# A change to a kernel

A Trainium2 kernel in raw Bass. Each change is traced through the code before it is run; then its result is given, and at the end why.

## The inputs

From the reference program:

~~~python
D_MODEL = 1024
BATCH = 1
SEQ = 1024
DEPTH = 1
CHUNK = 64
POOL_WIDTH = 1024
POOL_WINDOWS = (2, 4, 8, 16)
POOL_GROUPS = len(POOL_WINDOWS)
POOL_GROUP_WIDTH = POOL_WIDTH // POOL_GROUPS
HGRN_WIDTH = 1024
HGRN_EXPAND = 128
HGRN_HEADS = HGRN_WIDTH // HGRN_EXPAND
HGRN_HEAD_V = HGRN_WIDTH // HGRN_HEADS
MIX_WIDTH = POOL_WIDTH + HGRN_WIDTH
IN_WIDTH = 2 * POOL_WIDTH + 4 * HGRN_WIDTH
EPS = 1e-6
MIX_WIDTH_2 = D_MODEL
HEAD_DIM = 64
ATTN_WIDTH = MIX_WIDTH_2 // 2
ATTN_HEADS = ATTN_WIDTH // HEAD_DIM
SGU_WIDTH = MIX_WIDTH_2 - ATTN_WIDTH
SGU_GROUP_DIM = 64
SGU_GROUPS = SGU_WIDTH // SGU_GROUP_DIM
SGU_CHUNK = 128
DILATED_PATTERNS = ((128, 1), (512, 4), (2048, 16))
BLOCK_Q = 128
ROPE_THETA = 500000.0
ROT_DIM = HEAD_DIM // 4
ROT_HALF = ROT_DIM // 2
D_FF = ((8 * D_MODEL // 3 + 255) // 256) * 256
IN_PROJ_WIDTH = 3 * ATTN_WIDTH + 2 * SGU_WIDTH
RMS_EPS = 1e-6
LN_EPS = 1e-5
_drawn_inputs = setup_inputs
def setup_inputs(seed=0):
    out = dict(first_inputs(seed))
    for name, value in second_inputs(seed + 1).items():
        if name != "x":
            out[name + "_2"] = value
    return out
def setup_inputs(seed=0):
    import zlib
    import numpy as np
    out = dict(_drawn_inputs(seed))
    spreads = {}
    factors = {'ada_b': 3.178,
     'pool_scale': 12.975,
     'hgrn_norm_w': 10.055,
     'sgu_ln_gain_2': 6.401,
     'sgu_ln_bias_2': 35.819}
    for name, (base, spread) in spreads.items():
        noise = np.random.default_rng([zlib.crc32(name.encode()), seed]).standard_normal(out[name].shape)
        drawn = base * np.exp(spread * noise) if base else spread * noise
        out[name] = __import__('jax').numpy.asarray(drawn.astype(out[name].dtype))
    for name, factor in factors.items():
        out[name] = (out[name] * factor).astype(out[name].dtype)
    return out
~~~

## The kernel

This version passes the check below. Parts that the changes do not touch are left out, as marked.

~~~python
import math
from contextlib import ExitStack
import numpy as np
import concourse.bass as bass
import concourse.mybir as mybir
F32 = mybir.dt.float32
F32R = mybir.dt.float32r
I32 = mybir.dt.int32
ACT = mybir.ActivationFunctionType
ALU = mybir.AluOpType
AX = mybir.AxisListType
P = 128
D = 1024
S = 1024
KT = D // P
NT = S // P
HALF = 512
PAGE = 1024
HEADS = 8
SPANS = [64, 32, 16, 8, 4]
BASE = 4
NL = len(SPANS)
POOL_WINDOWS = (2, 4, 8, 16)
GROUPS = 4
# ... lines 25 to 34 left out
EPS = 1e-6
# ... lines 36 to 41 left out
NEG = -1e30
VEC = [("ada_b", 24), ("norm_pre_w", 8), ("pool_scale", 8), ("hgrn_lower_bounds", 8),
       ("hgrn_norm_w", 1), ("pre_mix_norm_2", 8), ("attn_out_norm_2", 4), ("sgu_out_norm_2", 4),
       ("pre_ffn_norm_2", 8), ("sgu_b_spatial_2", 8)]
VROW, VROWS = {}, 0
# ... lines 47 to 55 left out
RAW = 4
# ... lines 57 to 63 left out
BANK_OF = {name: b for b, name in enumerate(FIRST_PRODUCTS)}
# ... lines 65 to 88 left out
T_GROUPS = OJ // 2
# ... lines 90 to 92 left out
S0_BASE, SPAT_BASE, FREQ_BASE = 4 * T_GROUPS, 64 * T_GROUPS, 64 * T_GROUPS
# ... lines 94 to 114 left out
TASKS = 11
SPAN_TASK = [4, 5, 7, 8, 9]
SPAN_BANK = [6, 7, 6, 7, 6]
TASK_BASE, TASK_U, TASK_O, TASK_MS = 3, 6, 10, 11
C_U, C_G, C_Q, C_F, C_V, C_GH = 0, 8, 16, 24, 32, 40
IN2_BLOCKS = [0, 4, 1, 2, 3]
B_IQ, B_IK, B_IV, B_IU, B_IVS = [IN2_BLOCKS.index(_b) for _b in range(5)]
# ... lines 122 to 131 stand in the diff
def program(nc, ap):
    ctx = ExitStack()
    with ctx:
        def sb(name, shape, dt=F32):
            return ctx.enter_context(nc.sbuf_tensor(name, shape, dt))
        def sem(name):
            return ctx.enter_context(nc.semaphore(name))
        h_hi = sb("h_hi", [P, KT, S], F32R)
        h_hi_at = nc.sbuf_base - KT * S * 4
        h_lo = sb("h_lo", [P, KT, S], F32R)
        h_lo_at = nc.sbuf_base - KT * S * 4
        w_raw = sb("w_raw", [P, RAW, 1024])
        w_raw_at = nc.sbuf_base - RAW * 1024 * 4
        w_hi = sb("w_hi", [P, 2, 1024], F32R)
        w_hi_at = nc.sbuf_base - 2 * 1024 * 4
        w_lo = sb("w_lo", [P, 2, 1024], F32R)
        w_lo_at = nc.sbuf_base - 2 * 1024 * 4
        arena = sb("arena", [P, 27 * PAGE])
        arena_at = nc.sbuf_base - 27 * PAGE * 4
        ident = sb("ident", [P, P])
        ones = sb("ones", [P, P])
        cols = sb("cols", [P, VROWS])
        lvl_mask = sb("lvl_mask", [P, P + NL * 64], I32)
        st = sb("st", [P, 160])
        psum = ctx.enter_context(nc.psum_tensor("psum", [P, 8, HALF], F32))
        def rounded_pages(name, i, n):
            return nc.alloc_sbuf_tensor_at(name, [P, n * PAGE], F32R, offset=arena_at + i * PAGE * 4)
# ... lines 159 to 162 left out
        def page(i, n=1):
            return arena[:, i * PAGE:(i + n) * PAGE]
        def tiles(i, n=NT):
            return page(i, n).rearrange("p (t c) -> p t c", c=PAGE)
        def two_banks(slot):
            return psum[:, 2 * slot:2 * slot + 2, :].rearrange("p b n -> p (b n)")
        def half_bank(n, half):
            return 0 if n == 1 and half == 0 else 4
        def col(name, i=0, n=1):
            return cols[:, VROW[name] + i:VROW[name] + i + n]
        silu_c = st[:, 0:8]
        c_col = silu_c
        mod = st[:, 8:24]
        mul_a = st[:, 24:32]
        lb = st[:, 32:40]
        one_lb = st[:, 40:48]
        lb_tmp = st[:, 48:56]
        ss = st[:, 56:72]
        ms = st[:, 72:80]
        rstd = st[:, 80:88]
# ... lines 183 to 190 left out
        rstd_pair = [st[:, 152 + 4 * i:156 + 4 * i] for i in range(2)]
# ... lines 192 to 201 stand in the diff
        B_SIG, B_K, B_B, B_Q, B_QE, B_VT, B_V, B_KDT, B_KD, B_ATT = range(16, 26)
        B_SQ = 7
        B_S, B_D, B_K4, B_Q4 = 2, (3, 4, 5), 6, 1
        U_PAGES = [(16, 21), (17, 18)]
# ... lines 206 to 211 stand in the diff
        XR = tiles(0)
        XO = tiles(8)
# ... lines 214 to 217 left out
        spare_lo = nc.alloc_sbuf_tensor_at("spare_lo", [P, KT * S], F32, offset=h_lo_at).rearrange("p (k c) -> p k c", c=S)
# ... lines 219 to 228 left out
        for name, at in (("B22", w_hi_at), ("B21", w_lo_at)):
# ... lines 230 to 290 left out
        x_mid = [nc.dram_tensor(f"x_mid{i}", [NT, P, D], F32, kind="Internal").ap() for i in range(2)]
# ... lines 292 to 294 left out
        raw_in = [sem(f"raw_in{i}") for i in range(RAW)]
        w_rounded, w_ready, w_used = sem("w_rounded"), sem("w_ready"), sem("w_used")
# ... lines 297 to 310 stand in the diff
                                                    sem("lf_done"), sem("b_done"))
        eb_done, end_done, dk_done, ek_done, kdec_done, qe_done = (
            sem("eb_done"), sem("end_done"), sem("dk_done"), sem("ek_done"), sem("kdec_done"), sem("qe_done"))
        d_done, e_done, lvl_done, task_full = sem("d_done"), sem("e_done"), sem("lvl_done"), sem("task_full")
        d4_ref, d4_done, e4_done, kq4_done, base_done, att_zero = (
            sem("d4_ref"), sem("d4_done"), sem("e4_done"), sem("kq4_done"), sem("base_done"), sem("att_zero"))
# ... lines 317 to 319 left out
        pu_done, pgs_done, pg_done, win_step, pd_done, pm_full, pmix_done, pw_in, rc_in = (
            sem("pu_done"), sem("pgs_done"), sem("pg_done"), sem("win_step"), sem("pd_done"), sem("pm_full"),
            sem("pmix_done"), sem("pw_in"), sem("rc_in"))
# ... lines 323 to 325 left out
        in2_free, in2_full, lnrow_in, spat_in, bias_in, freq_in = (
# ... lines 327 to 339 left out
        silu_a_done, silu_b_done, act_a_done, act_b_done = (sem("silu_a_done"), sem("silu_b_done"), sem("act_a_done"),
# ... lines 341 to 357 stand in the diff
            q, turn = O_LANDED[name]
            s_, base = ob_in[q + (j // 4 if name != "B21" else 0)]
            return s_, base + (32 * turn if name != "B21" else 64)
# ... lines 361 to 363 left out
        w_in_fm, gate_fm, up_fm = fm(ap["w_in"]), fm(ap["w_gate_2"]), fm(ap["w_up_2"])
# ... lines 365 to 367 left out
        down_b = ap["w_down_2"][0].rearrange("(j e p) (n c) -> e n p j c", e=2, p=P, c=HALF)
# ... lines 369 to 379 stand in the diff
                src = ap[name]
                src = src[0] if len(src.shape) > 2 else src
                if name == "sgu_b_spatial_2":
# ... lines 383 to 407 stand in the diff
                    load(s, slot_fm(s), w_in_fm[h + (C_F, C_GH, C_V, C_Q)[s]])
# ... lines 409 to 412 left out
            def store_t(h):
                sp.wait_ge(tw_done, 4 * h + 4)
# ... lines 415 to 422 stand in the diff
                load_head(h)
                store_t(h - 2)
                load_t(h - 1)
            load_head(T_GROUPS + 1, range(1))
            store_t(T_GROUPS - 1)
# ... lines 428 to 437 stand in the diff
                sp.dma_start(ob[name][:, j:j + 2, :], src[:, j:j + 2, :]).then_inc(ob_in[q][0], 16)
            sp.wait_ge(w_used, U_OUT)
# ... lines 440 to 566 left out
        def _(pool):
            unit_scale = ones[:].rearrange("p (a n) -> p a n", a=1).to_broadcast([P, KT, P])
            def split(u, s, landed, after, by_act=0):
                c = s % 2
                raw = w_raw[:, s, :]
                pool.wait_ge(raw_in[s], landed)
                if after is not None:
# ... lines 574 to 585 stand in the diff
                else:
# ... lines 587 to 737 left out
        def _(pe):
# ... lines 739 to 746 left out
            def fm_half(c, out, half):
                for k in range(KT):
                    mm = fm_k(c, out[:, half * HALF:(half + 1) * HALF], k, half)
                return mm
# ... lines 751 to 775 left out
            def transpose_half(n, half, ks, src=None):
                for k in ks:
                    i = T_BASE[n] + KT * (1 - half) + k
                    if i - T_BASE[n] >= 4:
                        taken(i - 3)
                    for a in range(4):
                        t = 4 * half + a
                        mm = pe.transpose(psum[:, half_bank(n, half) + k % 4, a * P:(a + 1) * P], (Y if src is None else src)[:, t, k * P:(k + 1) * P], ident[:])
                    mm.then_inc(tr_full, 1)
            def fm_half_staged(n, half, c, out, src=None):
                first = T_BASE[n] + KT * (1 - half)
                o = out[:, half * HALF:(half + 1) * HALF]
                for k in range(KT):
                    if k < 4:
                        transpose_half(n, half, [k + 4], src)
                    taken(first + k + 1)
                    mm = fm_k(c, o, k, half)
# ... lines 793 to 810 stand in the diff
                fm_unit(j % 2, out).then_inc(w_used, 1)
            def blocks128(x, i):
                return x[:, i * P:(i + 1) * P]
            def task_t0(h):
                pe.wait_ge(vt_done, h + 1)
                if not (type(h) is int and h == 0):
# ... lines 817 to 867 left out
            def head(h, z):
# ... lines 869 to 886 left out
                z(3, 0)
# ... lines 888 to 914 stand in the diff
                if half:
                    mm.then_inc(w_used, 1)
            head(0, lambda j, half: z_half(1, j, half))
            with pe.Fori(2, HEADS) as it:
# ... lines 919 to 927 left out
            def pool_mix(g):
                pe.wait_ge(pd_done, 2 * g + 2)
                pe.wait_ge(pw_in, 32)
                gr = G_ORDER[g]
                pw = page(PW[gr // 2])[:, (gr % 2) * HALF:(gr % 2 + 1) * HALF].rearrange("p (c d) -> p c d", c=2)
                for dt in range(2):
                    if g:
# ... lines 935 to 940 stand in the diff
                                           page(U_PAGES[g % 2][c])[:, half * HALF:(half + 1) * HALF],
                                           start=(c == 0), stop=(c == 1))
                    mm.then_inc(pm_full, 1)
            def pool_half(j, half):
                if half == 0:
                    pool_slot(0, j)
                    pe.wait_ge(w_ready, U_POOL + j + 1)
                mm = fm_half(j % 2, two_banks(j % 2), half)
                if half:
                    mm.then_inc(w_used, 1)
            head(HEADS - 1, pool_half)
            for g in range(1, GROUPS):
                for j in range(4):
# ... lines 954 to 959 stand in the diff
# ... lines 960 to 962 left out
                pe.matmul(o, ah[:, at], bh, start=(j == 0), stop=False)
                pe.matmul(o, ah[:, at], bl, start=False, stop=False)
                return pe.matmul(o, al[:, at], bh, start=False, stop=(j == OJ - 1))
# ... lines 966 to 1232 left out
        def _(act):
# ... lines 1234 to 1240 stand in the diff
            def root(m):
                act.wait_ge(ms_done, m + 1)
                A(ms, ms, ACT.Sqrt).then_inc(sqrt_done, 1)
            def take_hi(n, mul=None, order=range(KT)):
                for a, k in enumerate(order):
                    act.wait_ge(tr_full, T_BASE[n] + a + 1)
                    src = two_banks(T_SLOTS[n][a % len(T_SLOTS[n])])
                    if mul is None:
                        copy(h_hi[:, k, :], src).then_inc(hi_done, 1)
                    else:
                        A(h_hi[:, k, :], src, ACT.Identity, scale=mul(k)).then_inc(hi_done, 1)
            def take_hi_half(n, half, mul):
                for k in range(KT):
# ... lines 1254 to 1281 stand in the diff
                A(page(B_D[j % 3]), page(B_D[j % 3]), ACT.Exp).then_inc(e_done, 1)
            def base_exp(h):
                act.wait_ge(d4_done, h + 1)
                A(page(B_K4), page(B_Q4), ACT.Exp, scale=-1.0).then_inc(e4_done, 1)
                A(page(B_Q4), page(B_Q4), ACT.Exp).then_inc(e4_done, 1)
            def front(it, z0):
                act.wait_ge(w_used, z0 + 1)
# ... lines 1289 to 1291 left out
            def gate_sig(it):
                act.wait_ge(w_used, 4 * it + 2)
# ... lines 1294 to 1297 left out
            def decays(it):
                act.wait_ge(b_done, it + 1)
# ... lines 1300 to 1313 stand in the diff
                span_exp(h, 1)
                if not (type(h) is int and h == 0):
                    o_squares(h - 1)
                act.wait_ge(b_done, h + 1)
                A(qe, bB, ACT.Exp).then_inc(eb_done, 1)
            def take_vk(h):
                act.wait_ge(task_full, TASKS * h + 1)
# ... lines 1321 to 1323 left out
            def o_squares(h):
                act.wait_ge(task_full, TASKS * h + TASK_O)
                A(page(B_SQ), two_banks(3), ACT.Square).then_inc(sq_done, 1)
            def o_norm(h):
                act.wait_ge(task_full, TASKS * h + TASK_MS)
                A(page(B_SQ), two_banks(2), ACT.Ln, scale=1.0 / P, bias=EPS).then_inc(ln_done, 1)
                act.wait_ge(ln_done, h + 1)
                A(page(B_SQ), page(B_SQ), ACT.Exp, scale=-0.5).then_inc(rs_done, 1)
            def mix_slot(it):
# ... lines 1333 to 1341 stand in the diff
                begin(h)
                front(it, 4 * it)
                if not (type(it) is int and it == 1):
# ... lines 1345 to 1712 left out
        def _(dve):
            TT, TS, STT = dve.tensor_tensor, dve.tensor_scalar, dve.scalar_tensor_tensor
# ... lines 1715 to 1720 left out
            def stats(m, src, width, eps):
                mean_square(src, width, eps)
                invert(m)
            def take_lo(n, mul=None, order=range(KT)):
                for a, k in enumerate(order):
# ... lines 1726 to 1730 left out
                    else:
                        STT(h_lo[:, k, :], src, mul(k), hi, ALU.mult, ALU.subtract).then_inc(lo_done, 1)
            def take_lo_half(n, half, mul):
                for k in range(KT):
                    dve.wait_ge(hi_done, T_BASE[n] + KT * (1 - half) + k + 1)
                    at = h_hi[:, k, half * HALF:(half + 1) * HALF].bitcast(F32)
                    STT(h_lo[:, k, half * HALF:(half + 1) * HALF], psum[:, half_bank(n, half) + k % 4, :], mul(k), at,
# ... lines 1738 to 1748 stand in the diff
                dve.wait_ge(lb_step, 3)
# ... lines 1750 to 1795 stand in the diff
                dve.wait_ge(gsig_done, it + 1)
                m = arena[:, bass.ds((MIX + 8 + it) * PAGE, PAGE)]
                TT(m, m, two_banks(1), ALU.mult).then_inc(g_done, 1)
            def gate_f(it):
                dve.wait_ge(sig_done, it + 1)
                dve.wait_ge(lb_step, 5)
# ... lines 1802 to 1905 left out
            def back_3(h):
                dve.wait_ge(rs_done, h + 1)
                t1 = page(B_SQ)
                STT(t1, two_banks(3), col("hgrn_norm_w"), t1, ALU.mult, ALU.mult).then_inc(o1_done, 1)
                dve.wait_ge(o1_done, h + 1)
                dve.wait_ge(g_done, h + 1)
                m = arena[:, bass.ds((MIX + 8 + h) * PAGE, PAGE)]
# ... lines 1913 to 1922 stand in the diff
            def step(it):
                def next_f():
                    gate_f(it)
                    decay_sums(it)
                spans(it - 1, lambda: gate_g(it), next_f)
                decayed_keys(it)
            for it in range(1, HEADS):
# ... lines 1930 to 1939 left out
            def window(g, c):
# ... lines 1941 to 1943 left out
                for a in range(G_ORDER[g] + 1):
                    dst = page((S_A, S_B)[a % 2])
# ... lines 1946 to 1953 left out
                STT(u[:, w:S], src[:, w:S], 1.0 / w, u[:, w:S], ALU.mult, ALU.subtract).then_inc(pd_done, 1)
                dve.wait_ge(pd_done, 2 * g + c + 1)
            def pool_out(g):
                for dt in range(2):
                    dve.wait_ge(pm_full, 2 * g + dt + 1)
# ... lines 1959 to 1964 stand in the diff
# ... lines 1965 to 1968 left out
            for g in range(1, GROUPS):
                for c in range(2):
# ... lines 1971 to 1976 stand in the diff
                    name = ("B11", "B21")[k // 4]
                    dve.wait_ge(hi_done, T_BASE[4] + k + 1)
                    STT(x_lo[name][:, k % 4, :], psum[:, 4 + k % 4, :], mul(k), x_hi[name][:, k % 4, :].bitcast(F32),
                        ALU.mult, ALU.subtract).then_inc(lo_done, 1)
# ... lines 1981 to 2533 left out
    bias = np.where(n > 0, np.log(np.maximum(n, 1)), NEG).astype(np.float32)
# ... lines 2535 to 2562 left out
~~~

## The check

Each version is built for the chip and then run in the instruction-level simulator with its race detector on. The run must end, and the outputs must be finite and agree with the reference within bounds. A version can fail by a data race, a semaphore race, a deadlock, NaN or inf, wrong values, a read of memory that it has not written, or a refusal by the build. The simulator fills memory that was never written with NaN and refuses most reads of bytes that still belong to an earlier tile.

## Change 1, to the kernel above

~~~diff
--- before.py
+++ after.py
@@ -122,10 +122,15 @@
 N_SGU, N_SGU_SQ, N_SGU_NORM = 8, 17, 28
 T_ORDER = [4, 5, 6, 7, 0, 1, 2, 3]
 PAIRS = [T_ORDER[2 * _r:2 * _r + 2] for _r in range(NT // 2)]
-M_NORM, M_LN, M_SGU, M_ATT = 0, 7, 8, 9
-M_RES = [1, 10, 16]
+M_NORM, M_LN, M_SGU, M_ATT = (0, 1), 8, 9, 10
+M_RES = [2, 11, 17]
 T_BASE = [0, 2 * KT, 4 * KT, 5 * KT, 6 * KT]
 T_END = 8 * KT
+X_BANKS = 7
+CHUNK_BUFS = 4
+GATE_PARTS = 2 * KT + 2
+def x_turn(half, k):
+    return KT * (1 - half) + k
 T_SLOTS = {2: [2, 3, 1]}
 Q_ORDER = [4, 5, 6, 7, 0, 1, 2, 3]
 Q_SLOT = {4: 2, 5: 0, 6: 1, 7: 2, 0: 3, 1: 2, 2: 3, 3: 2}
@@ -192,10 +197,12 @@
         den_ = page(26)[:, 0:AH * NT]
         X0 = 0
         ADA = 8
-        ACC = 17
-        GATE_W = [9, 10, 11, 12, 13, 14, 15, 24]
-        JUNK0, JUNK1 = 20, 21
-        ADAB = 22
+        ACC = 26
+        GATE_W = 25
+        VECS, SQUARES = 20, 21
+        WHOLE = [20, 21]
+        FIRST_HI, FIRST_LO = 22, 24
+        FIRST_RAW = 18
         GATE_ROW = 26
         NPOST = 25
         MIX = 0
@@ -206,6 +213,13 @@
         S_A, S_B = 22, 24
         PW = [23, 19]
         RC = 20
+        chunk_w = lambda c: page(ADA + 2 * (c % CHUNK_BUFS), 2).rearrange("p (k c) -> p k c", c=2 * P)
+        chunk_acc = lambda c: page(ACC)[:, 2 * P * (c % 4):2 * P * (c % 4 + 1)]
+        first_hi, first_lo = rounded_pages("first_hi", FIRST_HI, 2), rounded_pages("first_lo", FIRST_LO, 2)
+        first_hi, first_lo = [x.rearrange("p (u c) -> p u c", c=PAGE) for x in (first_hi, first_lo)]
+        first_raw = page(FIRST_RAW, 2).rearrange("p (u c) -> p u c", c=PAGE)
+        gate_part = [page(GATE_W)[:, h * HALF:(h + 1) * HALF] for h in range(2)]
+        acc_mm = psum[:, X_BANKS, P:P + 2 * KT]
         gate_row = page(GATE_ROW)
         mixp = [page(MIX + i) for i in range(16)]
         Y = tiles(16)
@@ -297,14 +311,13 @@
         c_in, const_in, vec_in, pos_in, row_in = sem("c_in"), sem("const_in"), sem("vec_in"), sem("pos_in"), sem("row_in")
         x_in = [sem(f"x_in{t}") for t in range(NT)]
         ada_in = [sem(f"ada_in{i}") for i in range(4)]
-        gate_in, gate_acc = sem("gate_in"), sem("gate_acc")
-        ones_set, vec_t, cols_done = sem("ones_set"), sem("vec_t"), sem("cols_done")
-        silu_done, ada_acc, mod_mm, mod_done = sem("silu_done"), sem("ada_acc"), sem("mod_mm"), sem("mod_done")
-        lb_step, lb_exp = sem("lb_step"), sem("lb_exp")
+        gate_in, gate_acc = [sem(f"gate_in{h}") for h in range(2)], sem("gate_acc")
+        ones_set, silu_done, ada_acc, mod_mm, mod_done = (sem("ones_set"), sem("silu_done"), sem("ada_acc"),
+                                                          sem("mod_mm"), sem("mod_done"))
+        lb_step = sem("lb_step")
         ss_done, ms_done, sqrt_done, rstd_done = sem("ss_done"), sem("ms_done"), sem("sqrt_done"), sem("rstd_done")
-        xn_done, tr_full, hi_done, lo_tmp, lo_done = (sem("xn_done"), sem("tr_full"), sem("hi_done"),
-                                                      sem("lo_tmp"), sem("lo_done"))
-        whole_done = sem("whole_done")
+        xn_done, tr_full, hi_done, lo_done = sem("xn_done"), sem("tr_full"), sem("hi_done"), sem("lo_done")
+        xt_dve, xt_act, first_ready = sem("xt_dve"), sem("xt_act"), sem("first_ready")
         sig_done, gsig_done, g_done, vt_done, q_done = (sem("sig_done"), sem("gsig_done"), sem("g_done"),
                                                         sem("vt_done"), sem("q_done"))
         f_done, k_done, fc_done, lf_done, b_done = (sem("f_done"), sem("k_done"), sem("fc_done"),
@@ -341,17 +354,21 @@
                                                             sem("act_b_done"))
         odd_sent, even_sent, as_done = sem("odd_sent"), sem("even_sent"), sem("as_done")
         a_in, a_ready = [sem(f"a_in{j}") for j in range(4)], sem("a_ready")
-        b_in = [(s_, 32) for s_ in ada_in] + [(bias_in, 16), (freq_in, FREQ_BASE + 16)]
+        b_in = [(s_, 64) for s_ in ada_in] + [(bias_in, 16), (freq_in, FREQ_BASE + 16)]
         b22_taken, t_sum, t_rounded = sem("b22_taken"), sem("t_sum"), sem("t_rounded")
         x_ready = {"T1": sem("t1_ready"), "T2": sem("t2_ready"), "T3": sem("t3_ready"), "T4": sem("t4_ready"),
                    "B22": sem("b22_ready")}
         ln2_done = sem("ln2_done")
         o_step, o_hi, oa_lo, ob_lo, o_ssum, o_tsum, o_sums, o_p1 = (yb_full, sp_hi, sp_lo, v_done, kd_done, pg_done, pd_done, gsig_done)
         tw_in, tw_done, tw_sent = spat_in, s0_done, freq_in
-        ob_in = [(c_in, 16), (const_in, 32), (vec_in, 16 * len(VEC)), (gate_in, 16 * KT), (rc_in, 16), (pw_in, 32), (pos_in, 16)]
+        ob_in = [(c_in, 16), (const_in, 32), (vec_in, 16 * len(VEC)), (gate_in[0], 16 * (KT + 1)), (rc_in, 16), (pw_in, 32), (pos_in, 16)]
         qb_in = {"B11": (c_in, 112), "B12": (const_in, 128), "B22": (rc_in, 48), "B21": (vec_in, 16 * len(VEC) + 64)}
         def landed_q(name):
             return qb_in[name][0], qb_in[name][1] + 16
+        def xt_taken(i):
+            k = i % KT
+            by_dve = (k % 2 == 0) == (i < KT)
+            return (xt_dve if by_dve else xt_act), 4 * (i // KT) + k // 2 + 1
         def raw_ready(k):
             return (lo_done if k % 2 else hi_done), T_BASE[3] + (2 if k in (4, 5) else 4 if k in (6, 7) else 6 if k < 2 else 8)
         def landed_b(name, j):
@@ -369,11 +386,22 @@
         @block.sync
         def _(sp):
             ada_v = ap["ada_w"][0].rearrange("(k p) n -> k p n", p=P)
-            def load_ada(k):
-                sp.dma_start(page(ADA + 2 * (k % 4), 2), ada_v[k][:, 0:2 * D]).then_inc(ada_in[k % 4], 16)
+            ada_c = ap["ada_w"][0].rearrange("(k p) (a f c) -> a f p k c", p=P, a=3, c=P)
+            def load_chunk(c):
+                for a in range(2):
+                    sp.dma_start(chunk_w(c)[:, :, a * P:(a + 1) * P], ada_c[a][c]).then_inc(ada_in[c % 4], 16)
+            def load_x0(t):
+                sp.dma_start(tiles(X0)[:, t, :], ap["x"][0, t * P:(t + 1) * P, :]).then_inc(x_in[t], 16)
+            def slot_fm(s):
+                return w_raw[:, s, :].rearrange("p (k c) -> p k c", c=P)
+            def slot_tm(s):
+                return w_raw[:, s, :].rearrange("p (k c) -> p k c", c=HALF)
+            def load(s, dst, src):
+                sp.dma_start(dst, src).then_inc(raw_in[s], 16)
             sp.dma_start(c_col, ap["c"].rearrange("a (k p) -> p (a k)", p=P), allow_slow_non_contiguous=True).then_inc(c_in, 16)
-            for k in range(4):
-                load_ada(k)
+            load_x0(4)
+            load_x0(6)
+            load_chunk(0)
             sp.dma_start(ident[:], ap["k_ident"]).then_inc(const_in, 16)
             for name, n in VEC:
                 r = VROW[name]
@@ -383,25 +411,20 @@
                     flat = src
                 else:
                     flat = src.rearrange("a (r c) -> (a r) c", c=P)
-                sp.dma_start(arena[r:r + n, JUNK0 * PAGE:JUNK0 * PAGE + P], flat).then_inc(vec_in, 16)
+                sp.dma_start(arena[r:r + n, VECS * PAGE:VECS * PAGE + P], flat).then_inc(vec_in, 16)
+            load_x0(0)
+            load_x0(2)
+            for s, c in enumerate((C_F, C_GH, C_V, C_Q)):
+                load(s, first_raw[:, s, :].rearrange("p (k c) -> p k c", c=P) if s < 2 else slot_fm(s), w_in_fm[c])
+            for c in range(1, KT):
+                if c >= CHUNK_BUFS:
+                    sp.wait_ge(ada_acc, KT * (c - CHUNK_BUFS + 1))
+                load_chunk(c)
+            for s in range(2):
+                sp.wait_ge(first_ready, 1)
+                load(s, slot_fm(s), w_in_fm[1 + (C_F, C_GH)[s]])
             sp.dma_start(lvl_mask[:], ap["k_level_mask"]).then_inc(const_in, 16)
-            for k in range(4, KT):
-                sp.wait_ge(ada_acc, k - 3)
-                load_ada(k)
-            def slot_fm(s):
-                return w_raw[:, s, :].rearrange("p (k c) -> p k c", c=P)
-            def slot_tm(s):
-                return w_raw[:, s, :].rearrange("p (k c) -> p k c", c=HALF)
-            def load(s, dst, src):
-                sp.dma_start(dst, src).then_inc(raw_in[s], 16)
-            for s, c in enumerate((C_F, C_GH, C_V, C_Q)):
-                load(s, slot_fm(s), w_in_fm[c])
             sp.dma_start(pos.bitcast(I32), ap["positions_2"][0].rearrange("(t p) -> p t", p=P), allow_slow_non_contiguous=True).then_inc(pos_in, 16)
-            sp.dma_start(arena[0:1, ADAB * PAGE:(ADAB + 1) * PAGE], ap["ada_b"][0:1, 2 * D:3 * D]).then_inc(row_in, 16)
-            sp.dma_start(page(NPOST), ap["norm_post_w"][0].partition_broadcast(P)).then_inc(row_in, 16)
-            sp.wait_ge(ada_acc, KT)
-            for k in range(KT):
-                sp.dma_start(page(GATE_W[k]), ada_v[k][:, 2 * D:3 * D]).then_inc(gate_in, 16)
             def load_head(h, slots=range(4)):
                 for s in slots:
                     sp.wait_ge(w_ready, 4 * h + s - 3)
@@ -415,8 +438,8 @@
                 for name in T_NAMES:
                     sp.dma_start(out_t[name][:, bass.ds(2 * h, 2), :], t_page[name]).then_inc(tw_sent, 16)
                 sp.wait_ge(tw_sent, 64 * h + 64)
-            load_head(1)
-            sp.wait_ge(gate_acc, KT)
+            load_head(1, range(2, 4))
+            sp.wait_ge(ada_acc, KT * KT)
             sp.wait_ge(tr_full, 2 * KT)
             load_t(0)
             with sp.Fori(2, T_GROUPS + 1) as h:
@@ -428,10 +451,25 @@
             load_head(T_GROUPS + 1, range(1, 4))
             with sp.Fori(T_GROUPS + 2, HEADS) as h:
                 load_head(h)
+            def load_gate(m):
+                k, h = m // 2, m % 2
+                if m >= 2:
+                    sp.wait_ge(gate_acc, m - 1)
+                if k < KT:
+                    sp.dma_start(gate_part[h], ada_v[k][:, 2 * D + h * HALF:2 * D + (h + 1) * HALF]).then_inc(gate_in[h], 16)
+                elif k == KT:
+                    sp.dma_start(gate_part[h][0:1, :], ap["ada_b"][0:1, 2 * D + h * HALF:2 * D + (h + 1) * HALF]).then_inc(gate_in[h], 16)
+                else:
+                    sp.dma_start(gate_part[h], ap["norm_post_w"][0, h * HALF:(h + 1) * HALF].partition_broadcast(P)).then_inc(row_in, 16)
+            gate_loads = {(2, 2): range(0, 2), (2, 3): range(2, 7), (3, 1): range(7, 12), (3, 2): range(12, 16), (3, 3): range(16, 20)}
             for i, g in enumerate(G_ORDER):
                 for s in range(4):
                     sp.wait_ge(w_ready, U_POOL + 4 * i + s - 3)
                     load(s, slot_fm(s), w_in_fm[2 * g + s // 2 + (C_U, C_G)[s % 2]])
+                    if (i, s) == (2, 2):
+                        sp.wait_ge(task_full, TASKS * (HEADS - 1) + TASK_O)
+                    for m in gate_loads.get((i, s), ()):
+                        load_gate(m)
             def load_out(name, j):
                 q = O_LANDED[name][0] + (j // 4 if name != "B21" else 0)
                 src = out_t[name] if name[0] == "T" else out_w[int(name[1] == "1")][int(name[2] == "2")]
@@ -574,12 +612,20 @@
                     pool.wait_ge(*after)
                 pool.tensor_tensor(w_hi[:, c, :].rearrange("p (a n) -> p a n", n=P), raw.rearrange("p (a n) -> p a n", n=P),
                                    unit_scale, ALU.mult).then_inc(w_rounded, 1)
-                pool.wait_ge(w_rounded, u + (1 - by_act))
+                pool.wait_ge(w_rounded, u + (2 * KT - 3 - by_act))
                 pool.tensor_tensor(w_lo[:, c, :], raw, w_hi[:, c, :].bitcast(F32), ALU.subtract).then_inc(w_ready, 1)
+            TT = pool.tensor_tensor
+            for s in range(4):
+                pool.wait_ge(raw_in[s], 16)
+            for k in range(KT):
+                at = slice(k * P, (k + 1) * P)
+                pool.wait_ge(w_rounded, 2 * k + 1)
+                x = TT(w_lo[:, :, at], first_raw[:, :, at], w_hi[:, :, at].bitcast(F32), ALU.subtract)
+                x.then_inc(first_ready, 1) if k < KT - 1 else x.then_inc(w_ready, 2)
+                pool.wait_ge(w_rounded, 2 * k + 2)
+                x = TT(first_lo[:, :, at], w_raw[:, 2:4, at], first_hi[:, :, at].bitcast(F32), ALU.subtract)
+                x.then_inc(first_ready, 1) if k < KT - 1 else x.then_inc(w_ready, 2)
             pool.wait_ge(ones_set, 1)
-            for s in range(4):
-                split(s, s, 16, None if s < 2 else (w_used, s - 1))
-            TT = pool.tensor_tensor
             def t_sum_ahead(i, name):
                 if name == "T3":
                     pool.wait_ge(tw_in, 64 * i)
@@ -793,18 +839,41 @@
                 return mm
             def ready(u):
                 pe.wait_ge(w_ready, u + 1)
+            x0 = tiles(X0)
+            def x_transposes(half):
+                for k in range(KT):
+                    i = x_turn(half, k)
+                    if i >= X_BANKS:
+                        pe.wait_ge(*xt_taken(i - X_BANKS))
+                    for a in range(4):
+                        t = 4 * half + a
+                        mm = pe.transpose(psum[:, i % X_BANKS, a * P:(a + 1) * P], x0[:, t, k * P:(k + 1) * P], ident[:])
+                    mm.then_inc(tr_full, 1)
+            def chunk_sums(c):
+                pe.wait_ge(ada_acc, KT * (c + 1))
+                pe.wait_ge(mod_done, 2 * c if c else 1)
+                for a in range(2):
+                    mm = pe.matmul(acc_mm[:, 2 * c + a:2 * c + a + 1], chunk_acc(c)[:, a * P:(a + 1) * P], ones[:, 0:1], start=True, stop=True)
+                mm.then_inc(mod_mm, 1)
+            def first_weights(u):
+                return [x[:, u % 2, :] for x in ((w_hi, w_lo) if u < 2 else (first_hi, first_lo))]
+            def first_k(u, half, k):
+                wh, wl = [x[:, k * P:(k + 1) * P] for x in first_weights(u)]
+                xh, xl = [x[:, k, half * HALF:(half + 1) * HALF] for x in (h_hi, h_lo)]
+                o = psum[:, 2 * u + half, :]
+                pe.matmul(o, wh, xh, start=(k == 0), stop=False)
+                pe.matmul(o, wh, xl, start=False, stop=False)
+                return pe.matmul(o, wl, xh, start=False, stop=(k == KT - 1))
+            pe.wait_ge(const_in, 16)
+            pe.wait_ge(xn_done, 4)
+            x_transposes(1)
             pe.wait_ge(vec_in, 16 * len(VEC))
-            pe.wait_ge(const_in, 32)
-            pe.transpose(psum[:, 1, 0:VROWS], arena[0:VROWS, JUNK0 * PAGE:JUNK0 * PAGE + P], ident[0:VROWS, 0:VROWS]).then_inc(vec_t, 1)
-            x0 = tiles(X0)
+            pe.transpose(psum[:, X_BANKS, 0:VROWS], arena[0:VROWS, VECS * PAGE:VECS * PAGE + P], ident[0:VROWS, 0:VROWS]).then_inc(mod_mm, 1)
+            pe.wait_ge(ones_set, 1)
+            chunk_sums(0)
             pe.wait_ge(xn_done, NT)
-            transpose_half(0, 1, range(4), x0)
-            pe.wait_ge(ada_acc, KT)
-            pe.wait_ge(ones_set, 1)
-            acc = page(ACC, 2)
-            for f in range(16):
-                mm = pe.matmul(psum[:, 0, f:f + 1], acc[:, f * P:(f + 1) * P], ones[:, 0:1], start=True, stop=True)
-            mm.then_inc(mod_mm, 1)
+            x_transposes(0)
+            chunk_sums(1)
             V, KD, ATTN, SST = page(B_V), page(B_KD), page(B_ATT), page(B_S)
             def z_unit(u, j, out):
                 pe.wait_ge(w_ready, u + 1)
@@ -888,27 +957,37 @@
                 task_span(h, 3)
                 z(3, 1)
                 task_span(h, 4)
-            pe.wait_ge(mod_done, 1)
-            ready(0)
-            fm_half_staged(0, 1, 0, two_banks(0), x0)
-            transpose_half(0, 0, range(4), x0)
-            ready(1)
-            fm_half(1, two_banks(1), 1)
-            fm_half_staged(0, 0, 0, two_banks(0), x0).then_inc(w_used, 1)
-            fm_half(1, two_banks(1), 0).then_inc(w_used, 1)
-            pe.wait_ge(sig_done, 1)
-            z_unit(2, 2, two_banks(0))
-            pe.wait_ge(gate_acc, KT)
-            pe.wait_ge(row_in, 32)
-            for n in range(2):
-                pe.matmul(psum[:, 6 + n, :], ones[:], page(GATE_W[0])[:, n * HALF:(n + 1) * HALF], start=True, stop=False)
-                mm = pe.matmul(psum[:, 6 + n, :], ones[0:1, :], arena[0:1, ADAB * PAGE + n * HALF:ADAB * PAGE + (n + 1) * HALF],
-                               start=False, stop=True)
-            mm.then_inc(mod_mm, 1)
-            pe.wait_ge(g_done, 1)
-            z_unit(3, 3, two_banks(1))
+            for i in range(2 * KT - X_BANKS, 2 * KT):
+                pe.wait_ge(*xt_taken(i))
+            for k in range(KT):
+                if k + 2 < KT:
+                    chunk_sums(k + 2)
+                if k < KT - 1:
+                    pe.wait_ge(first_ready, 2 * k + 2)
+                else:
+                    ready(3)
+                pe.wait_ge(hi_done, 2 * k + 2)
+                pe.wait_ge(lo_done, 2 * k + 2)
+                for u in range(3):
+                    for half in range(2):
+                        mm = first_k(u, half, k)
+                    if k == KT - 1:
+                        mm.then_inc(w_used, 1)
+                first_k(3, 0, k)
+            pe.wait_ge(mod_done, 2 * KT + 1)
+            for k in range(KT):
+                mm = first_k(3, 1, k)
+            mm.then_inc(w_used, 1)
+            def gate_rows():
+                pe.wait_ge(gate_acc, GATE_PARTS)
+                pe.wait_ge(pmix_done, 4)
+                for n in range(2):
+                    mm = pe.matmul(psum[:, 6 + n, :], ones[:], page(ACC)[:, n * HALF:(n + 1) * HALF], start=True, stop=True)
+                mm.then_inc(mod_mm, 1)
             def z_half(it, j, half):
                 if half == 0:
+                    if type(it) is int and j == 1:
+                        pe.wait_ge(g_done, 1)
                     pe.wait_ge((vt_done, q_done, sig_done, g_done)[j], it + j // 2)
                     pe.wait_ge(w_ready, 4 * it + (j + 1))
                 mm = fm_half(j % 2, two_banks(j % 2), half)
@@ -935,6 +1014,8 @@
                         pe.wait_ge(pmix_done, 2 * g + dt - 1)
                     else:
                         pe.wait_ge(o1_done if dt == 0 else ln_done, HEADS)
+                    if g == GROUPS - 2 and dt == 1:
+                        pe.wait_ge(mod_done, 2 * KT + 2)
                     for half in range(2):
                         for c in range(2):
                             mm = pe.matmul(psum[:, 4 + 2 * dt + half, :], pw[:, c, dt * P:(dt + 1) * P],
@@ -954,6 +1035,8 @@
                     pool_unit(g, j)
                     if g == 1 and j < 2:
                         (task_o, task_ms)[j](HEADS - 1)
+                    if g == GROUPS - 1 and j == 2:
+                        gate_rows()
                 pool_mix(g - 1)
             def out_tile(n, j, t):
                 at = slice(t * P, (t + 1) * P)
@@ -1234,7 +1317,7 @@
             A = act.activation
             def copy(out, in_):
                 return A(out, in_, ACT.Copy)
-            for t in range(NT):
+            for t in (5, 7, 1, 3):
                 act.dma_start(tiles(X0)[:, t, :], ap["x"][0, t * P:(t + 1) * P, :]).then_inc(x_in[t], 16)
             act.wait_ge(c_in, 16)
             A(silu_c, c_col, ACT.Silu).then_inc(silu_done, 1)
@@ -1254,28 +1337,54 @@
                     act.wait_ge(tr_full, T_BASE[n] + KT * (1 - half) + k + 1)
                     A(h_hi[:, k, half * HALF:(half + 1) * HALF], psum[:, half_bank(n, half) + k % 4, :], ACT.Identity,
                       scale=mul(k)).then_inc(hi_done, 1)
-            for t in range(NT):
+            def x_square(i, t):
                 act.wait_ge(x_in[t], 16)
-                if t:
-                    act.wait_ge(ss_done, t)
-                A(page(JUNK1), tiles(X0)[:, t, :], ACT.Square, accum_out=ss[:, t:t + 1]).then_inc(ss_done, 1)
-            root(M_NORM)
-            act.wait_ge(rstd_done, 1)
-            for t in T_ORDER:
+                if i:
+                    act.wait_ge(ss_done, i)
+                A(page(SQUARES), tiles(X0)[:, t, :], ACT.Square, accum_out=ss[:, t:t + 1]).then_inc(ss_done, 1)
+            def x_root(half):
+                act.wait_ge(ms_done, M_NORM[1 - half] + 1)
+                q = ms[:, 4 * half:4 * half + 4]
+                A(q, q, ACT.Sqrt).then_inc(sqrt_done, 1)
+            def xt_copy(half, k):
+                i = x_turn(half, k)
+                act.wait_ge(tr_full, i + 1)
+                copy(spare_lo[:, k, half * HALF:(half + 1) * HALF], psum[:, i % X_BANKS, :]).then_inc(xt_act, 1)
+            def first_round(k):
+                at = slice(k * P, (k + 1) * P)
+                copy(w_hi[:, :, at], first_raw[:, :, at]).then_inc(w_rounded, 1)
+                copy(first_hi[:, :, at], w_raw[:, 2:4, at]).then_inc(w_rounded, 1)
+            for i, t in enumerate((4, 5, 6, 7)):
+                x_square(i, t)
+            x_root(1)
+            for i, t in enumerate((0, 1, 2, 3)):
+                x_square(4 + i, t)
+            x_root(0)
+            for k in (1, 3):
+                xt_copy(1, k)
+            act.wait_ge(rstd_done, 2)
+            for t in (2, 3):
                 A(tiles(X0)[:, t, :], tiles(X0)[:, t, :], ACT.Identity, scale=rstd[:, t:t + 1]).then_inc(xn_done, 1)
+            for k in (5, 7):
+                xt_copy(1, k)
+            for k in (0, 2, 4, 6):
+                xt_copy(0, k)
+            for s in range(4):
+                act.wait_ge(raw_in[s], 16)
+            first_round(0)
+            first_round(1)
+            for k in range(KT):
+                act.wait_ge(mod_done, 2 * k + 3)
+                for half in (1, 0):
+                    act.wait_ge(*xt_taken(x_turn(half, k)))
+                A(h_hi[:, k, :], spare_lo[:, k, :], ACT.Identity, scale=mul_a[:, k:k + 1], bias=mod[:, k:k + 1]).then_inc(hi_done, 1)
+                if k >= 2:
+                    act.wait_ge(lo_done, 2 * k - 2)
+                A(page(WHOLE[k % 2]), spare_lo[:, k, :], ACT.Identity, scale=mul_a[:, k:k + 1], bias=mod[:, k:k + 1]).then_inc(hi_done, 1)
+                if k + 2 < KT:
+                    first_round(k + 2)
             act.wait_ge(lb_step, 1)
-            A(lb_tmp, lb_tmp, ACT.Exp).then_inc(lb_exp, 1)
-            act.wait_ge(mod_done, 2)
-            for half in (1, 0):
-                for k in range(KT):
-                    i = KT * (1 - half) + k
-                    act.wait_ge(tr_full, i + 1)
-                    src = psum[:, half_bank(0, half) + k % 4, :]
-                    A(h_hi[:, k, half * HALF:(half + 1) * HALF], src, ACT.Identity, scale=mul_a[:, k:k + 1], bias=mod[:, k:k + 1]).then_inc(hi_done, 1)
-                    if k % 2:
-                        if i >= 2:
-                            act.wait_ge(lo_done, i - 1)
-                        A(page(JUNK0)[:, HALF:D], src, ACT.Identity, scale=mul_a[:, k:k + 1], bias=mod[:, k:k + 1]).then_inc(whole_done, 1)
+            A(lb_tmp, lb_tmp, ACT.Exp).then_inc(silu_done, 1)
             bB, qe, vt = page(B_B), page(B_QE), page(B_VT)
             def span_exp(h, j):
                 act.wait_ge(d_done, NL * h + j + 1)
@@ -1300,14 +1409,14 @@
                 A(end_decay, bB.rearrange("p (c t) -> p c t", t=P)[:, :, P - 1], ACT.Exp).then_inc(end_done, 1)
                 act.wait_ge(dk_done, it + 1)
                 A(page(B_KDT), page(B_KDT), ACT.Exp).then_inc(ek_done, 1)
-            def take_q(it, z0):
+            def take_q(it, z0, slot=1):
                 act.wait_ge(w_used, z0 + 4)
                 if not (type(it) is int and it == 0):
                     act.wait_ge(lvl_done, NL * it)
-                copy(page(B_Q), two_banks(1)).then_inc(q_done, 1)
-            def take_v(it, z0):
+                copy(page(B_Q), two_banks(slot)).then_inc(q_done, 1)
+            def take_v(it, z0, slot=0):
                 act.wait_ge(w_used, z0 + 3)
-                copy(vt, two_banks(0)).then_inc(vt_done, 1)
+                copy(vt, two_banks(slot)).then_inc(vt_done, 1)
             def begin(h):
                 base_exp(h)
                 span_exp(h, 0)
@@ -1333,9 +1442,9 @@
                 return arena[:, bass.ds((MIX + 8 + it) * PAGE, PAGE)]
             front(0, 0)
             gate_sig(0)
-            take_v(0, 0)
+            take_v(0, 0, 2)
             log_f(0)
-            take_q(0, 0)
+            take_q(0, 0, 3)
             decays(0)
             def step(it):
                 h = it - 1
@@ -1738,11 +1847,12 @@
                         ALU.mult, ALU.subtract).then_inc(lo_done, 1)
             dve.memset(ones[:], 1.0).then_inc(ones_set, 1)
             def small_vectors():
-                dve.wait_ge(vec_t, 1)
-                dve.tensor_copy(cols[:], psum[:, 1, 0:VROWS]).then_inc(cols_done, 1)
-                dve.wait_ge(cols_done, 1)
+                dve.wait_ge(mod_mm, 1)
+                dve.tensor_copy(cols[:], psum[:, X_BANKS, 0:VROWS]).then_inc(mod_done, 1)
+                dve.wait_ge(mod_done, 1)
+            def lower_bounds():
                 TT(lb_tmp, col("hgrn_lower_bounds", 0, 8), col("hgrn_lower_bounds", 0, 8), ALU.subtract).then_inc(lb_step, 1)
-                dve.wait_ge(lb_exp, 1)
+                dve.wait_ge(silu_done, 2)
                 dve.reciprocal(lb, lb_tmp).then_inc(lb_step, 1)
                 dve.wait_ge(lb_step, 2)
                 TT(lb_tmp, lb_tmp, lb, ALU.mult).then_inc(lb_step, 1)
@@ -1750,46 +1860,61 @@
                 TT(lb, lb_tmp, lb_tmp, ALU.subtract).then_inc(lb_step, 1)
                 dve.wait_ge(lb_step, 4)
                 TS(one_lb, lb, -1.0, 1.0, ALU.mult, ALU.add).then_inc(lb_step, 1)
+            def x_stats(half):
+                dve.wait_ge(ss_done, 4 * (2 - half))
+                TS(ms[:, 4 * half:4 * half + 4], ss[:, 4 * half:4 * half + 4], 1.0 / D, EPS, ALU.mult, ALU.add).then_inc(ms_done, 1)
+            def x_rstd(half):
+                dve.wait_ge(sqrt_done, M_NORM[1 - half] + 1)
+                dve.reciprocal(rstd[:, 4 * half:4 * half + 4], ms[:, 4 * half:4 * half + 4]).then_inc(rstd_done, 1)
+                dve.wait_ge(rstd_done, M_NORM[1 - half] + 1)
+            def x_scale(t):
+                TS(tiles(X0)[:, t, :], tiles(X0)[:, t, :], rstd[:, t:t + 1], None, ALU.mult).then_inc(xn_done, 1)
+            def xt_copy(half, k):
+                i = x_turn(half, k)
+                dve.wait_ge(tr_full, i + 1)
+                dve.tensor_copy(spare_lo[:, k, half * HALF:(half + 1) * HALF], psum[:, i % X_BANKS, :]).then_inc(xt_dve, 1)
+            def chunk_sum(c):
+                dve.wait_ge(ada_in[c % 4], 32 * (c // 4 + 1))
+                w, acc = chunk_w(c), chunk_acc(c)
+                TS(acc, w[:, 0, :], silu_c[:, 0:1], None, ALU.mult).then_inc(ada_acc, 1)
+                for k in range(1, KT):
+                    dve.wait_ge(ada_acc, KT * c + k)
+                    STT(acc, w[:, k, :], silu_c[:, k:k + 1], acc, ALU.mult, ALU.add).then_inc(ada_acc, 1)
+            def chunk_shift(c):
+                dve.wait_ge(mod_mm, c + 2)
+                by_chunk = lambda x: x.rearrange("p (a k) -> p k a", a=2)[:, c, :]
+                TT(by_chunk(mod), acc_mm[:, 2 * c:2 * c + 2], by_chunk(col("ada_b", 0, 16)), ALU.add).then_inc(mod_done, 1)
+                dve.wait_ge(mod_done, 2 * c + 2)
+                STT(mul_a[:, c:c + 1], mod[:, 8 + c:9 + c], 1.0, col("norm_pre_w", c), ALU.add, ALU.mult).then_inc(mod_done, 1)
+            def low_part(k):
+                dve.wait_ge(hi_done, 2 * k + 2)
+                TT(h_lo[:, k, :], page(WHOLE[k % 2]), h_hi[:, k, :].bitcast(F32), ALU.subtract).then_inc(lo_done, 2)
+            x_stats(1)
+            x_rstd(1)
+            for t in (4, 5, 6, 7):
+                x_scale(t)
             dve.wait_ge(silu_done, 1)
-            acc = page(ACC, 2)
-            x0 = tiles(X0)
+            chunk_sum(0)
+            x_stats(0)
+            small_vectors()
+            for k in (0, 2):
+                xt_copy(1, k)
+            x_rstd(0)
+            for t in (0, 1):
+                x_scale(t)
+            for k in (4, 6):
+                xt_copy(1, k)
+            chunk_shift(0)
+            chunk_sum(1)
+            for k in (1, 3, 5, 7):
+                xt_copy(0, k)
             for k in range(KT):
-                if k == 4:
-                    dve.wait_ge(ss_done, NT)
-                    stats(M_NORM, ss[:, 0:8], D, EPS)
-                dve.wait_ge(ada_in[k % 4], 16 * (k // 4 + 1))
-                w = page(ADA + 2 * (k % 4), 2)
-                if k == 0:
-                    TS(acc, w, silu_c[:, 0:1], None, ALU.mult).then_inc(ada_acc, 1)
-                else:
-                    dve.wait_ge(ada_acc, k)
-                    STT(acc, w, silu_c[:, k:k + 1], acc, ALU.mult, ALU.add).then_inc(ada_acc, 1)
-            small_vectors()
-            dve.wait_ge(mod_mm, 1)
-            TT(mod, psum[:, 0, 0:16], col("ada_b", 0, 16), ALU.add).then_inc(mod_done, 1)
-            dve.wait_ge(mod_done, 1)
-            STT(mul_a, mod[:, 8:16], 1.0, col("norm_pre_w", 0, 8), ALU.add, ALU.mult).then_inc(mod_done, 1)
-            dve.wait_ge(mod_done, 2)
-            for half in (1, 0):
-                for k in range(KT):
-                    i = KT * (1 - half) + k
-                    dve.wait_ge(hi_done, i + 1)
-                    if k % 2:
-                        dve.wait_ge(whole_done, i // 2 + 1)
-                        x = page(JUNK0)[:, HALF:D]
-                    else:
-                        if i:
-                            dve.wait_ge(lo_done, i - 1)
-                        x = page(JUNK0)[:, 0:HALF]
-                        TS(x, psum[:, half_bank(0, half) + k % 4, :], mul_a[:, k:k + 1], mod[:, k:k + 1], ALU.mult, ALU.add).then_inc(lo_tmp, 1)
-                        dve.wait_ge(lo_tmp, i // 2 + 1)
-                    TT(h_lo[:, k, half * HALF:(half + 1) * HALF], x, h_hi[:, k, half * HALF:(half + 1) * HALF].bitcast(F32), ALU.subtract).then_inc(lo_done, 1)
-            gate_sum = page(GATE_W[0])
-            dve.wait_ge(gate_in, 16 * KT)
-            TS(gate_sum, gate_sum, silu_c[:, 0:1], None, ALU.mult).then_inc(gate_acc, 1)
-            for k in range(1, KT):
-                dve.wait_ge(gate_acc, k)
-                STT(gate_sum, page(GATE_W[k]), silu_c[:, k:k + 1], gate_sum, ALU.mult, ALU.add).then_inc(gate_acc, 1)
+                if k + 2 < KT:
+                    chunk_sum(k + 2)
+                if k + 1 < KT:
+                    chunk_shift(k + 1)
+                low_part(k)
+            lower_bounds()
             sig, kk_, bb, qq, qe = page(B_SIG), page(B_K), page(B_B), page(B_Q), page(B_QE)
             b_chunks = bb.rearrange("p (c t) -> p c t", t=P)
             def gate_g(it):
@@ -1913,10 +2038,6 @@
                 TT(m, m, t1, ALU.mult).then_inc(o_done, 1)
             gate_f(0)
             gate_g(0)
-            dve.wait_ge(mod_mm, 2)
-            dve.wait_ge(row_in, 32)
-            TT(gate_row, two_banks(3), page(NPOST), ALU.mult).then_inc(mod_done, 1)
-            dve.wait_ge(mod_done, 3)
             dve.memset(page(B_ATT), 0.0).then_inc(att_zero, 1)
             decay_sums(0)
             decayed_keys(0)
@@ -1959,6 +2080,23 @@
                     dve.wait_ge(pg_done, 2 * g + dt + 1)
                     m = mixp[2 * G_ORDER[g] + dt]
                     STT(m, two_banks(2 + dt), col("pool_scale", 2 * G_ORDER[g] + dt), m, ALU.mult, ALU.mult).then_inc(pmix_done, 1)
+            def gate_sum(m):
+                k, h = m // 2, m % 2
+                acc = page(ACC)[:, h * HALF:(h + 1) * HALF]
+                dve.wait_ge(gate_in[h], 16 * (k + 1))
+                if k:
+                    dve.wait_ge(gate_acc, m - 1)
+                if k == 0:
+                    TS(acc, gate_part[h], silu_c[:, 0:1], None, ALU.mult).then_inc(gate_acc, 1)
+                elif k < KT:
+                    STT(acc, gate_part[h], silu_c[:, k:k + 1], acc, ALU.mult, ALU.add).then_inc(gate_acc, 1)
+                else:
+                    TT(acc[0:1, :], acc[0:1, :], gate_part[h][0:1, :], ALU.add).then_inc(gate_acc, 1)
+            def gate_rows():
+                dve.wait_ge(mod_mm, KT + 2)
+                dve.wait_ge(row_in, 32)
+                TT(gate_row, two_banks(3), page(NPOST), ALU.mult).then_inc(mod_done, 1)
+            gate_sums = {(1, 1): range(0, 5), (2, 0): range(5, 10), (2, 1): range(10, 14), (3, 0): range(14, 18)}
             h = HEADS - 1
             spans(h, lambda: pool_gate(0, 0), lambda: pool_gate(0, 1))
             dve.wait_ge(task_full, TASKS * h + TASK_O)
@@ -1971,6 +2109,10 @@
                     window(g, c)
                     if g > 1 or c:
                         pool_gate(g, c)
+                    for m in gate_sums.get((g, c), ()):
+                        gate_sum(m)
+                if g == GROUPS - 1:
+                    gate_rows()
                 pool_out(g - 1)
             def take_b11(mul, ks):
                 for k in ks:
~~~

### Trace

1. Hunks in order.
- Constants: M_NORM becomes a pair; X_BANKS=7, CHUNK_BUFS=4, GATE_PARTS=18, x_turn.
- Pages: ACC 26, GATE_W 25, VECS 20, SQUARES 21, WHOLE 20/21, FIRST_HI 22-23, FIRST_LO 24-25, FIRST_RAW 18-19. Views: chunk_w on pages 8-15, chunk_acc on page 26, acc_mm in bank 7, columns 128-143.
- Semaphores: gate_in is split; xt_dve, xt_act and first_ready are new; vec_t, cols_done, lb_exp, lo_tmp and whole_done are gone. b_in and ob_in bases change; xt_taken is added.
- SP: chunked ada loads, half of the x loads, first weights into FIRST_RAW and w_raw 2-3, gate loads moved into the pool phase.
- Pool: rounding offset 13; first low parts into w_lo and FIRST_LO.
- PE: x transposes over banks 0-6, chunk sums in bank 7, first units k-outer in all banks, gate_rows late.
- ACT: x squares, roots, copies, first_round, h_hi; take_v and take_q from slots 2 and 3.
- DVE: chunk sums, shifts, low parts, gate sums; the block `dve.wait_ge(mod_mm, 2)` ... `dve.wait_ge(mod_done, 3)` before the memset of B_ATT is removed.

2. Semaphore constants. ada_in gets two DMAs per chunk and two chunks per semaphore: 64, which b_in states. gate_in[0] gets k=0..8, 9*16, which ob_in states. mod_mm: vector transpose 1, chunks to 9, gate rows 10 = KT+2. mod_done: 1 for cols, 2 per chunk to 17, gate rows 18 = 2*KT+2. w_rounded: 16 from first_round, then u=4 makes 17 = 4+13. w_ready: two increments of 2 give 4, so `ready(3)` is met. These agree.

3. Does the chunk pipeline cycle? PE `chunk_sums(c)` waits ada_acc 8(c+1) and mod_done 2c. At c=2: ada_acc 24 comes from chunk_sum(2), the first item of DVE's k=0 trip; mod_done 4 is the add of chunk_shift(1), whose wait mod_mm 3 is met by PE's chunk_sums(1), issued before the loop. Middle, c=5: mod_done 10 from shift(4), needing mod_mm 6 from chunk_sums(4), one trip earlier. Last, c=7: mod_done 14 from shift(6). low_part(k) waits hi_done 2k+2, and ACT waits mod_done 2k+3, given by shift(k) earlier. No cycle. The acc_mm add of chunk c-1 precedes the next bank 7 write through mod_done 2c, so there is no bank conflict there either.

4. Are chunk buffers overwritten early? SP waits ada_acc 8(c-3) before chunk c: c=4 waits 8, all of chunk 0. chunk_acc(4) reuses columns 0-255 of page 26: chunk_sum(4) runs at k=2, after chunk_shift(2) at k=1, which waited mod_mm 4; PE had read chunk 0 by mod_mm 2. Closed by `dve.wait_ge(mod_mm, c + 2)`.

5. x transposes. Turn i uses bank i%7; i=7 waits xt_taken(0): xt_dve 1. i=8 (k=0 of half 0) has by_dve false, so it is xt_act 5, the fifth ACT copy, xt_copy(0,0): matches ACT's order 1,3,5,7,0,2,4,6. Before first_k, turns 9-15 are awaited, which frees banks 0-6. Bank 7 is first overwritten by first_k(3,1), after mod_done 17. h_lo aliases spare_lo: low_part(k) waits hi_done 2k+2, after both ACT reads of row k. WHOLE on page 20: the vector rows were transposed before mod_done 1, and ACT waits mod_done 3.

6. Late gate. Sum m is placed at (1,1) 0-4, (2,0) 5-9, (2,1) 10-13, (3,0) 14-17; load m waits gate_acc m-1. m=6 at SP (2,3) needs 5, given at (1,1). m=11 at (3,1) needs 10, given at (2,0), whose sums 7-9 are loaded in the same (3,1) after 6-8. m=19 needs 18. SP's first load into page 25 waits task_full 7*11+10, past the last use of B_ATT by task_o. PE gate_rows waits pmix_done 4, from pool_out(0) and pool_out(1), before DVE's g=3 trip. It frees banks 6-7; pool_mix(2) with dt=1 waits mod_done 18. DVE writes gate_row (page 26) after mod_mm 10, so PE has read ACC. No cycle, no conflict.

7. The FIRST pages against B pages. FIRST_LO is pages 24 and 25; `first_weights(u)` takes `x[:, u % 2, :]`, so unit 3 reads its low weights from page 25, and B_ATT is page 25 (ninth after 16). Who writes page 25 next? DVE: `dve.memset(page(B_ATT), 0.0)`, the whole page, right after gate_f(0) and gate_g(0). When is PE finished with it? After the final loop `first_k(3, 1, k)`, whose last matmul gives w_used 4. What does the memset wait for?
- gate_f(0): sig_done 1, from front(0,0), which waits w_used 1; and lb_step 5, from lower_bounds, independent of unit 3.
- gate_g(0): gsig_done 1, from gate_sig(0), which waits `w_used, 4 * it + 2` = 2.
- Nothing between gate_g(0) and the memset; the block formerly there is removed.
So the printed chain guarantees w_used 2 only. Some of gate_f, front and gate_sig is left out, but ACT runs `take_q(0, 0, 3)`, the wait on w_used 4, after gate_sig.

8. Does PE order rescue it? At k=7 the increments come for u=0,1,2 in turn. After w_used 2 there remain six matmuls of unit 2, three of first_k(3,0,7), then 24 of first_k(3,1,k), eight of which use wl from page 25. The wait on mod_done 17 between them was satisfied by chunk_shift(7), well before. At roughly 0.2 us per 512-column matmul that leaves about 7 us, during which ACT finishes two short stages and DVE a few elementwise ops. The memset can land within the unit-3 loop. The engines are independent; the Trainium skill's overview says they are ordered only by semaphores. So PE's read and DVE's write of page 25 are unordered.

9. Similar place: B_KDT is page 23, unit 3's high weights. decayed_keys(0) comes after decay_sums(0), which depends on log_f, after take_v at w_used 3. Its own waits are left out, so nothing is decided there; step 7 stands without it.

10. Weighing: no deadlock or count fault was found. The memset of page 25 against the PE's read of first_lo for unit 3 is a write-after-read with no semaphore between, and the timing makes actual overlap plausible. The forecast is a data race reported on page 25; wrong values would only be its consequence.

Verdict before the run: it fails with a data race (chance of passing: 10 in 100).

### Result

The version deadlocked.

~~~text
DeadlockException: Deadlock detected!
simulate(): machine quiescent with 36 timeline(s) still parked — deadlock:
  core 0 I-10411: parked on SemWait { wait: SyncWait { sync_type: semaphore, id: 130, ant_name: Some("mod_mm"), wait_mode: sem_ge_imm, wait_value: Some(1), wait_reg: None }, receive_overhead_ns: 7 }
  core 0 I-105: parked on SemWait { wait: SyncWait { sync_type: semaphore, id: 129, ant_name: Some("ada_acc"), wait_mode: sem_ge_imm, wait_value: Some(16), wait_reg: None }, receive_overhead_ns: 0 }
  core 0 I-1693: parked on SemWait { wait: SyncWait { sync_type: semaphore, id: 141, ant_name: Some("xt_dve"), wait_mode: sem_ge_imm, wait_value: Some(1), wait_reg: None }, receive_overhead_ns: 29 }
  core 0 I-8127: parked on SemWait { wait: SyncWait { sync_type: semaphore, id: 136, ant_name: Some("rstd_done"), wait_mode: sem_ge_imm, wait_value: Some(2), wait_reg: None }, receive_overhead_ns: 8 }
[cut]
~~~

## Trying a fix

DVE is parked in `small_vectors()` on `mod_mm` 1, before its first `xt_copy(1, k)`. PE gives that count only after `x_transposes(1)`, whose turn 7 reuses bank 0 and waits for `xt_taken(0)`, which is `xt_dve` 1. Only DVE's `xt_copy(1, 0)` supplies it, so the two engines wait in a circle. `rstd_done` 2 (ACT) and `ada_acc` 16 (SP, before chunk 5) wait for later DVE work; the rest of the message is cut. The changed DVE order sets it off. A repair can free bank 0 before DVE waits for the vector transpose; moving the call keeps all seven banks and PE's order. Steps 7 and 8 also hold: the memset of page 25 needs `w_used` 4. A wait there also covers page 23 against `decayed_keys(0)`.

~~~diff
--- before.py
+++ after.py
@@ -1897,7 +1897,7 @@
             chunk_sum(0)
             x_stats(0)
-            small_vectors()
             for k in (0, 2):
                 xt_copy(1, k)
+            small_vectors()
             x_rstd(0)
             for t in (0, 1):
@@ -2039,4 +2039,5 @@
             gate_f(0)
             gate_g(0)
+            dve.wait_ge(w_used, 4)
             dve.memset(page(B_ATT), 0.0).then_inc(att_zero, 1)
             decay_sums(0)
~~~

Turns 0 and 2 need no earlier DVE copy, so DVE can supply `xt_dve` 1, PE finishes turn 7 and gives `mod_mm` 1, and `cols` is still ready before `chunk_shift(0)`. PE reaches `w_used` 4 without `att_zero`, so the second wait makes no circle and orders page 25. No count changes. The remaining risk is a conflict in left-out lines: an early write to page 24 by `gate_f(0)`, or a head task using slot 3 before `take_q`. A pass is more likely than not. Chance of passing: 66 in 100.

The patched version passed the check.

The run confirms that the deadlock is gone; the patched version was not run on a chip. The move cures the cycle and keeps the seven banks. The sentence above that the changed DVE order sets the deadlock off is wrong: before the change, too, DVE called `small_vectors()` ahead of its first read of an x transpose. What the change made new is that PE transposes the vector rows behind the reuse of a bank that DVE must empty; the patch answers this on DVE's side. The wait on `w_used` 4 orders the page 25 memset, but no run tested it alone. It also holds `decay_sums(0)` back until unit 3 is finished. Any write of page 23 that `decayed_keys(0)` makes on DVE is behind the wait too; whether that page needed it rests on left-out lines.

## Why change 1 failed

The deciding rule comes from the code and the message: a wait holds everything behind it on its engine, and each of the two waits needed an increment behind the other. Before the change PE transposed the vector rows ahead of any x transpose, so no bank reuse stood in front of them. A chip would hang too (not run): the Trainium skill's page on debugging hangs lists unsatisfiable semaphore waits as a cause of hangs.

The trace in hindsight. Step 5 went wrong. It computed that "i=7 waits xt_taken(0): xt_dve 1" but listed only ACT's copy order, never DVE's. It took "the vector rows were transposed before mod_done 1" as given, without asking what lets PE reach that transpose. Step 3 searched for a cycle only from the chunk loop on. Step 10's "no deadlock or count fault was found" therefore missed one that DVE's list, read against PE's, shows from printed lines alone.

The race of steps 7 and 8, the page 25 memset against unit 3's low weights, is shown by no run: the first stopped earlier, and the patched version already waits for `w_used` 4 before the memset. In the failing version the printed chain does reach only `w_used` 2.

To carry over. When a change makes one engine rotate through buffers, such as PSUM banks, that another engine empties, list both engines' instructions in issue order and check that no reuse wait needs a copy queued behind a wait on something that the first engine issues after that reuse wait.
